# A change to a kernel

A Trainium2 kernel in raw Bass. Each change is traced through the code before it is run; then its result is given, and at the end why.

## The inputs

From the reference program:

~~~python
D_MODEL = 1024
BATCH = 1
SEQ = 256
DEPTH = 1
N_META = 16
CONV_W = D_MODEL // 2
CONV_GROUPS = 8
LRU_W = D_MODEL // 2
LRU_HEADS = 8
D_MIX = CONV_W + LRU_W
D_IN = 2 * CONV_W + 2 * LRU_W
CONV_K = 31
LRU_CONV_K = 4
RG_C = 8.0
N_EXPERTS = 32
TOP_K = 4
D_EXPERT = D_MODEL
SWIGLU_ALPHA = 1.702
SWIGLU_LIMIT = 7.0
NORM_EPS = 1e-6
LN_EPS = 1e-5
kernel_name = "hymba_conformer_rglru_moe_block"
_drawn_inputs = setup_inputs
def setup_inputs(seed: int = 0) -> dict:
    key = jax.random.key(seed)
    ks = jax.random.split(key, 24)
    f32 = jnp.float32
    L = DEPTH
    nrm = lambda k, shape, fan_in: jax.random.normal(k, shape, f32) * (fan_in ** -0.5)
    small = lambda k, shape, s=0.02: jax.random.normal(k, shape, f32) * s
    blk = LRU_W // LRU_HEADS
    u = jax.random.uniform(ks[14], (L, LRU_W), f32, 0.9, 0.999)
    a0 = u ** (1.0 / RG_C)
    lam = jnp.log(a0) - jnp.log1p(-a0)
    return {
        "x": jax.random.normal(ks[0], (BATCH, SEQ, D_MODEL), f32),
        "meta_tokens": jax.random.normal(ks[1], (N_META, D_MODEL), f32),
        "g_mix": 1.0 + small(ks[2], (L, D_MODEL)),
        "w_in": nrm(ks[3], (L, D_MODEL, D_IN), D_MODEL),
        "conv_dw_w": nrm(ks[4], (L, CONV_K, CONV_W), CONV_K),
        "conv_dw_b": small(ks[5], (L, CONV_W)),
        "conv_ln_g": 1.0 + small(ks[6], (L, CONV_W)),
        "conv_ln_b": small(ks[7], (L, CONV_W)),
        "lru_conv_w": nrm(ks[8], (L, LRU_CONV_K, LRU_W), LRU_CONV_K),
        "lru_conv_b": small(ks[9], (L, LRU_W)),
        "lru_wa": nrm(ks[10], (L, LRU_HEADS, blk, blk), blk),
        "lru_ba": small(ks[11], (L, LRU_W)),
        "lru_wx": nrm(ks[12], (L, LRU_HEADS, blk, blk), blk),
        "lru_bx": small(ks[13], (L, LRU_W)),
        "lru_lambda": lam,
        "w_out": nrm(ks[15], (L, D_MIX, D_MODEL), D_MIX),
        "g_ffn": 1.0 + small(ks[16], (L, D_MODEL)),
        "w_router": nrm(ks[17], (L, D_MODEL, N_EXPERTS), D_MODEL),
        "b_router": small(ks[18], (L, N_EXPERTS), 0.01),
        "w_gate_up": nrm(ks[19], (L, N_EXPERTS, D_MODEL, 2 * D_EXPERT), D_MODEL),
        "b_gate_up": small(ks[20], (L, N_EXPERTS, 2 * D_EXPERT)),
        "w_down": nrm(ks[21], (L, N_EXPERTS, D_EXPERT, D_MODEL), D_EXPERT),
        "b_down": small(ks[22], (L, N_EXPERTS, D_MODEL)),
        "g_final": 1.0 + small(ks[23], (D_MODEL,)),
    }
def setup_inputs(seed=0):
    import zlib
    import numpy as np
    out = dict(_drawn_inputs(seed))
    spreads = {}
    factors = {'lru_ba': 14.985, 'lru_bx': 10.75, 'b_gate_up': 5.563, 'b_down': 6.398, 'g_final': 8.45}
    for name, (base, spread) in spreads.items():
        noise = np.random.default_rng([zlib.crc32(name.encode()), seed]).standard_normal(out[name].shape)
        drawn = base * np.exp(spread * noise) if base else spread * noise
        out[name] = __import__('jax').numpy.asarray(drawn.astype(out[name].dtype))
    for name, factor in factors.items():
        out[name] = (out[name] * factor).astype(out[name].dtype)
    return out
~~~

## The kernel

This version passes the check below. Parts that the changes do not touch are left out, as marked.

~~~python
import concourse.bass as bass
from concourse import mybir
from concourse.alu_op_type import AluOpType as ALU
from contextlib import ExitStack
import numpy as np
f32 = mybir.dt.float32
bf16 = mybir.dt.bfloat16
i32 = mybir.dt.int32
ACT = mybir.ActivationFunctionType
AX = mybir.AxisListType
P = 128
D = 1024
KD = D // P
META = 16
SEQ = 256
T = META + SEQ
TT = SEQ // P
CW = 512
CC = CW // P
TAPS = 31
POOL_TAPS = (9, 10, 10, 11)
PROD = 4
LTAPS = 4
NE = 32
TOPK = 4
F2 = 2 * D
SLOTS = 64
EXTRA = SEQ // SLOTS - 1
CAND = EXTRA * NE
XCOLS = 16
ITEMS = NE + XCOLS
# ... lines 32 to 37 stand in the diff
NG = 2 * KD
GP = 4
PK = KD // GP
C_ID, C_TRI, C_SLOT = 0, P, 2 * P
C_TRI96 = 3 * P
C_RR = C_TRI96 + CAND
C_THRB = C_RR + P
C_SEL = C_THRB + P
C_IOTA = C_SEL + NE + 1
C_EID = C_IOTA + XCOLS
# ... lines 48 to 65 left out
def build(nc, x, meta, g_mix, w_in, cdw, cdb, clg, clb, lcw, lcb, lwa, lba, lwx, lbx, lam,
          w_out, g_ffn, w_router, b_router, w_gu, b_gu, w_dn, b_dn, g_final, const, out):
    ctx = ExitStack()
    with ctx:
        def sb(name, cols, dt=f32):
            return ctx.enter_context(nc.sbuf_tensor(name, [P, cols], dt))
        def sem(name):
            return ctx.enter_context(nc.semaphore(name))
        gu_ring = ctx.enter_context(nc.sbuf_tensor("gu_ring", [P, 2, KD, F2], f32))
        dn_odd = ctx.enter_context(nc.sbuf_tensor("dn_odd", [P, KD // 2, D], f32))
        dn_ring = ctx.enter_context(nc.sbuf_tensor("dn_ring", [P, KD, D], f32))
        xh = ctx.enter_context(nc.sbuf_tensor("xh", [P, TT, D], f32))
        reg2 = sb("reg2", KD * T)
        reg3 = sb("reg3", KD * T)
        reg4 = sb("reg4", CC * 302 + T + CC * SEQ + SEQ)
        bgu = sb("bgu", 512)
        tails = sb("tails", 512)
        cst = sb("cst", C_COLS)
        ones = sb("ones", P)
        ones_b, tri_b = sb("ones_b", P, bf16), sb("tri_b", P, bf16)
        colv = sb("colv", CC * NV + NG)
        wr = ctx.enter_context(nc.sbuf_tensor("wr", [P, KD, NE], f32))
        tiny = sb("tiny", 112)
        gffn = sb("gffn", KD)
        ident = cst[:, C_ID:C_ID + P]
        tri = cst[:, C_TRI:C_TRI + P]
# ... lines 92 to 97 stand in the diff
        o += CC * 275
        lru = []
        for _ in range(5):
            lru.append(scr[:, o:o + CC * T].rearrange("p (c t) -> p c t", c=CC))
            o += CC * T
            if len(lru) == 2:
                o = 0
        rg, lu, ltau, li, lr = lru
        metah = gu_ring[0:META, 1, KD - 1, 0:D]
        vrow = gu_ring[0:NV, 1, KD - 2, 0:CW]
# ... lines 108 to 111 left out
        sig = reg4[:, o:o + T]
        o += T
# ... lines 114 to 118 left out
        bdiag = xh[:, 0, :].rearrange("p (c n) -> p c n", c=2 * CC)
        dg = yc[:, 0, :].rearrange("p (t n) -> p t n", t=TT)
        prod = xh[:, 1, :].rearrange("p (i t) -> p i t", i=PROD)
        lamc = tiny[:, 32:36]
        dgm = yc[0:META, 1, 0:META]
        hsq = xh[:, 1, :].rearrange("p (d t) -> p d t", d=4)
        xn = xh
        hT = xT[:, :, META:]
        dn_1 = reg2[:, 0:2 * D].rearrange("p (k n) -> p k n", k=2)
        o = 0
        xgT = reg3[:, 0:512].rearrange("p (k s) -> p k s", k=KD)
        xgn = reg3[:, 512:1024]
        xglu = reg3[:, 1024:1536]
        sigm = reg3[:, 1536:2048]
# ... lines 133 to 180 left out
        ssq = tiny[:, 0:3]
        rstd = tiny[:, 3:6]
        sp2 = tiny[:, 8:12]
        hba, hbx = tiny[:, 40:44], tiny[:, 24:28]
        spt = [tiny[:, 12 + 4 * i:16 + 4 * i] for i in range(4)]
        std2, rstd2 = tiny[:, 28:30], tiny[:, 30:32]
        ssq3, rstd3 = tiny[:, 40:44], tiny[:, 44:46]
        gfin = reg2[:, 0:D]
# ... lines 189 to 192 left out
        bank = [pair[i // 2][:, 512 * (i % 2):512 * (i % 2) + 512] for i in range(4)]
# ... lines 194 to 204 left out
        def col(v, c):
            return colv[:, c * NV + v:c * NV + v + 1]
        def gcol(k):
            return colv[:, CC * NV + k:CC * NV + k + 1]
        id_in, x_in, meta_in = sem("id_in"), [sem("x_in0"), sem("x_in1")], sem("meta_in")
        g_in, lam_in, vec_in, cst_in = sem("g_in"), sem("lam_in"), sem("vec_in"), sem("cst_in")
# ... lines 211 to 218 left out
        gu_used = [sem("gu_used0"), sem("gu_used1")]
        row_in, row_used = [sem(f"row_in{j}") for j in range(GP)], sem("row_used")
        last_in = [sem("last_in0"), sem("last_in1")]
        dn_used = sem("dn_used")
        wout_used = sem("wout_used")
        dv = sem("dve_step")
        bd_zero, wr_ok = sem("bd_zero"), sem("wr_ok")
        set_ok, g_ps, g_ok, vecT, vec_ok = sem("set_ok"), sem("g_ps"), sem("g_ok"), sem("vecT"), sem("vec_ok")
        sq0_ok, ms_ok, rt_ok, dg_ok, rb_ps = sem("sq0_ok"), sem("ms_ok"), sem("rt_ok"), sem("dg_ok"), sem("rb_ps")
        xT_ps, xT_dve, xT_act, uT_ok = sem("xT_ps"), sem("xT_dve"), sem("xT_act"), sem("uT_ok")
# ... lines 229 to 235 stand in the diff
        lns_ok, yn_ok = sem("lns_ok"), sem("yn_ok")
        mixc_ok, mixl_ok, h_ps, h_ok = sem("mixc_ok"), sem("mixl_ok"), sem("h_ps"), sem("h_ok")
        hsq_ok, lgp_ps, lgT_ok, lgn_ps = sem("hsq_ok"), sem("lgp_ps"), sem("lgT_ok"), sem("lgn_ps")
        rt2_ok, rinv2_ok, back_ps, xn_ok = sem("rt2_ok"), sem("rinv2_ok"), sem("back_ps"), sem("xn_ok")
        ex_in, ex_ok, mask_ok, pos_ps = sem("ex_in"), sem("ex_ok"), sem("mask_ok"), sem("pos_ps")
        x_dve, x_pe, fx_ok, q_ok = sem("x_dve"), sem("x_pe"), sem("fx_ok"), sem("q_ok")
        oh_ok, gath_ps, xg_ok = sem("oh_ok"), sem("gath_ps"), sem("xg_ok")
        xgc_ok, xgT_ps = sem("xgc_ok"), sem("xgT_ps")
        first_ps, first_ok, sqs_ok = sem("first_ps"), sem("first_ok"), sem("sqs_ok")
        glu_ok, gu_read, sg_ok, act_ok = sem("glu_ok"), sem("gu_read"), sem("sg_ok"), sem("act_ok")
# ... lines 246 to 264 left out
        def head_slot(odd):
            return (dn_odd[:, :, :] if odd else dn_ring[:, 0:4, :]).rearrange("p k n -> p (k n)")
        def head_part(odd, a, b):
            return (dn_odd if odd else dn_ring)[:, a:b, :].rearrange("p k n -> p (k n)")
        def head_rows(e, a, b):
            return dn_v[e, 0, :, D * a:D * b]
        def quarter_slot(j):
            return dn_ring[:, 4 + 2 * j:6 + 2 * j, :].rearrange("p k n -> p (k n)")
        def quarter_rows(e, j):
            return dn_v[e, 1, :, 2 * D * j:2 * D * (j + 1)]
        def half_slot():
            return dn_ring[:, 4:8, :].rearrange("p k n -> p (k n)")
        vec_rows = [(V_CW, TAPS, cdw[0]), (V_CB, 1, cdb), (V_LG, 1, clg), (V_LB, 1, clb), (V_LW, LTAPS, lcw[0]),
                    (V_LCB, 1, lcb), (V_BA, 1, lba), (V_BX, 1, lbx)]
        block = ctx.enter_context(nc.Block())
        @block.sync
        def _(sp):
# ... lines 282 to 297 left out
            sp.wait_ge(bd_zero, 1)
            for w, src in enumerate((lwa, lwx)):
                s4 = src[0].rearrange("(c h) i j -> h i c j", h=2)
                for h in range(2):
                    sp.dma_start(bdiag[64 * h:64 * h + 64, CC * w:CC * (w + 1), 64 * h:64 * h + 64], s4[h]).then_inc(lruw_in, 16)
# ... lines 303 to 320 left out
            def gu_part(s, e, done, j):
                sp.wait_ge(gu_used[s], done * 2 + (j + 5))
                sp.dma_start(gu_half(s, j), gu_half_rows(e, j)).then_inc(guh_in[s][j], 16)
            def gu_load(s, e, done):
                for j in range(2):
                    gu_part(s, e, done, j)
# ... lines 327 to 329 left out
            def tail_quarter(e, j, done):
                if j:
                    sp.wait_ge(y_ps, done + 1)
                else:
                    sp.wait_ge(dn_used, done * 2 + 2)
                sp.dma_start(quarter_slot(j), quarter_rows(e, j)).then_inc(tail_q[j], 16)
            def tail_quarters(e, done):
                tail_quarter(e, 0, done)
                tail_quarter(e, 1, done)
            def tail(e, done):
                sp.wait_ge(y_ps, done + 1)
                sp.dma_start(half_slot(), dn_v[e, 1]).then_inc(half_in, 16)
            for j in range(GP):
                if j == GP - 1:
# ... lines 344 to 349 stand in the diff
            def first_tail(j):
                if j == 0:
                    sp.wait_ge(wout_used, 3)
                else:
                    sp.wait_ge(h_ps, KD)
                sp.dma_start(quarter_slot(j), quarter_rows(0, j)).then_inc(tail_q[j], 16)
            sp.wait_ge(z_ps, CC + 2)
            second_load(2)
            sp.wait_ge(z_ps, KD)
            second_load(3)
            sp.dma_start(reg2[:, 0:2 * D], quarter_rows(1, 0)).then_inc(tail_q[0], 16)
# ... lines 361 to 427 left out
            for j in range(2):
                sp.dma_start(dn_ring[:, 6 + j, :], dn_v[NE - 1, 1, :, D * (2 + j):D * (3 + j)]).then_inc(last_in[j], 16)
# ... lines 430 to 432 left out
                with sp.Fori(0, n_x) as q:
                    e = sp.value_load(qi[0:1, bass.ds(q, 1)], min_val=0, max_val=NE - 1)
                    gu_load(0, e, q + (NE // 2 - 1))
                    head(e, 0, q + (NE - 1))
                    tail(e, q + (NE - 1))
            for i, (t, b) in enumerate(((0, 0), (0, 1), (1, 1))):
                h = slice(512 * b, 512 * b + 512)
                sp.wait_ge(out_ok, i + 1)
                sp.dma_start(out[0, t * P:(t + 1) * P, h], outb[:, t, h]).then_inc(out_done, 16)
# ... lines 442 to 450 stand in the diff
                for i in range(POOL_TAPS[c]):
                    pool.wait_ge(prod_act, n + 1)
                    if i:
                        pool.wait_ge(sum_pool, n)
                    nc.gpsimd.tensor_tensor(yc[:, c, :], yc[:, c, :], prod[:, n % PROD, :], ALU.add).then_inc(sum_pool, 1)
                    n += 1
            pool.wait_ge(route_in, 48)
            pool.wait_ge(g_ok, 1)
            for k in range(KD):
                ins = nc.gpsimd.tensor_scalar(wr[:, k, :], wr[:, k, :], gcol(KD + k), None, ALU.mult)
            ins.then_inc(wr_ok, 1)
            nc.gpsimd.memset(ones_b[:, :], 1.0).then_inc(tri_ok, 1)
            pool.wait_ge(cst_in, 16)
            nc.gpsimd.tensor_copy(tri_b[:, :], tri).then_inc(tri_ok, 1)
        @block.scalar
        def _(act):
            act.dma_start(metah, meta).then_inc(meta_in, 16)
            for r, row in enumerate((g_mix, g_ffn)):
                act.dma_start(grow[KD * r:KD * (r + 1), :], row[0].rearrange("(k n) -> k n", k=KD)).then_inc(g_in, 16)
            act.dma_start(lamc, lam[0].rearrange("(c p) -> p c", p=P), allow_slow_non_contiguous=True).then_inc(lam_in, 16)
            act.wait_ge(set_ok, 1)
            nc.scalar.activation(tiny[:, 38:39], one_col, ACT.Sqrt)
            act.wait_ge(meta_in, 16)
# ... lines 474 to 491 stand in the diff
                    nc.scalar.activation(out, src, ACT.Copy, scale=col(V_CW + k, c)).then_inc(tap_act, 1)
                else:
                    nc.scalar.activation(out, src, ACT.Identity, scale=col(V_CW, c), bias=col(V_CB, c)).then_inc(tap_act, 1)
            gate_sigmoid(0)
            n = 0
            for c in range(CC):
                act.wait_ge(z_dve, c + 1)
                act.wait_ge(vec_ok, 1)
                first_tap(c, 2, yc[:, c, :])
                for i in range(POOL_TAPS[c]):
# ... lines 502 to 504 left out
                    nc.scalar.activation(prod[:, n % PROD, :], gpad[:, c, META + k:META + k + SEQ], ACT.Copy, scale=col(V_CW + k, c)).then_inc(prod_act, 1)
# ... lines 506 to 511 left out
            def lru_gelu(c):
                act.wait_ge(zg_ps, CC + c + 1)
                nc.scalar.activation(rg[:, c, META:], bank[2 * (c % 2) + 1][:, META:T], ACT.Gelu_apprx_tanh).then_inc(zr_act, 1)
            def lru_rx(c):
                b = 2 * (c % 2)
                act.wait_ge(z_ps, CC + c + 1)
                if c == 0:
                    act.wait_ge(rx_zero, 1)
                nc.scalar.activation(rx[:, c, 3:3 + T], bank[b][:, 0:T], ACT.Copy).then_inc(zx_act, 1)
                act.wait_ge(zx_act, c + 1)
                nc.scalar.activation(lu[:, c, :], rx[:, c, 0:T], ACT.Identity, scale=col(V_LW, c), bias=col(V_LCB, c)).then_inc(tap_act, 1)
# ... lines 523 to 528 left out
            for c in range(CC):
                act.wait_ge(xc_ok, c + 1)
                nc.scalar.activation(lnsq[:, c, :], yc[:, c, :], ACT.Square).then_inc(sq2_ok, 1)
            nc.scalar.activation(tiny[:, 38:39], one_col, ACT.Sqrt)
            lru_rx(2)
            act.wait_ge(var_ps, 1)
            nc.scalar.activation(lnr, bank[5][:, 0:SEQ], ACT.Sqrt, scale=1.0 / CW, bias=ln_eps).then_inc(lns_ok, 1)
            def lru_gate(c):
                act.wait_ge(lg_ps, c + 1)
                nc.scalar.activation(ltau[:, c, :], bank[6 - 2 * (c % 2)][:, 0:T], ACT.Tanh, scale=0.5, bias=hba[:, c:c + 1]).then_inc(lg_act, 1)
                nc.scalar.activation(li[:, c, :], bank[7 - 2 * (c % 2)][:, 0:T], ACT.Tanh, scale=0.5, bias=hbx[:, c:c + 1]).then_inc(lg_act, 1)
                act.wait_ge(lg_act, 3 * c + 1)
# ... lines 541 to 547 stand in the diff
            for c in range(CC):
                act.wait_ge(yn_ok, c + 1)
                nc.scalar.activation(yc[:, c, :], yc[:, c, :], ACT.Silu, bias=col(V_LB, c), scale=col(V_LG, c)).then_inc(mixc_ok, 1)
            lru_gelu(3)
            lru_rx(3)
            for c in range(1, CC):
                lru_gate(c)
            act.wait_ge(lr_act, CC)
            for c in range(0, CC, 2):
                nc.scalar.activation(ltau[:, c:c + 2, :], ltau[:, c:c + 2, :], ACT.Sqrt).then_inc(sq_ok, 1)
            for c in range(CC):
                act.wait_ge(rinv_ok, c + 1)
                nc.scalar.activation(rx[:, c, 0:T], lr[:, c, :], ACT.Identity, scale=2.0, bias=minus_one).then_inc(la_act, 1)
            for d in range(KD):
# ... lines 562 to 564 left out
                nc.scalar.activation(hsq[:, d % 4, :], hT[:, d, :], ACT.Square).then_inc(hsq_ok, 1)
            act.wait_ge(lgn_ps, 1)
            nc.scalar.activation(std2, lgn[:, :, NE], ACT.Sqrt, scale=1.0 / D, bias=eps_col).then_inc(rt2_ok, 1)
            act.wait_ge(rinv2_ok, 1)
            for i, (b, t) in enumerate(((0, 0), (0, 1), (1, 0), (1, 1))):
                act.wait_ge(back_ps, i + 1)
                nc.scalar.activation(xn[:, t, :].rearrange("q (h c p) -> q h c p", h=2, c=4)[:, :, :, 64 * b:64 * b + 64],
                                     accb[t][b][:, :].rearrange("q (p c h) -> q h c p", c=4, h=2), ACT.Copy,
                                     scale=rstd2[:, t:t + 1]).then_inc(xn_ok, 1)
            act.wait_ge(ex_in, 1)
            for t in range(TT):
                nc.scalar.activation(ex[:, t, :], ex[:, t, :], ACT.Exp, scale=rstd2[:, t:t + 1]).then_inc(ex_ok, 1)
            def gather_copy(n):
                act.wait_ge(gath_ps, n)
                nc.scalar.activation(xgn, tb[:, :], ACT.Copy).then_inc(xgc_ok, 1)
            def expert(n):
                act.wait_ge(glu_ok, n + 1)
                nc.scalar.activation(sigm, xglu, ACT.Sigmoid, scale=1.702).then_inc(sg_ok, 1)
                gather_copy(n + 1)
                act.wait_ge(gT_ps, n + 1)
                nc.scalar.activation(gT, gub[1][:, 0:SEQ], ACT.Copy).then_inc(gT_ok, 1)
                act.wait_ge(aT_ps, n + 1)
                nc.scalar.activation(actT, gub[0][:, :], ACT.Copy).then_inc(aT_ok, 1)
                act.wait_ge(y_ps, n + 1)
                nc.scalar.activation(yv, db[:, :], ACT.Copy).then_inc(y_ok, 1)
# ... lines 590 to 592 left out
            def sigmoid(n):
                act.wait_ge(glu_ok, n + 1)
                nc.scalar.activation(sigm, xglu, ACT.Sigmoid, scale=1.702).then_inc(sg_ok, 1)
            def gates_copy(n):
                act.wait_ge(gT_ps, n + 1)
                nc.scalar.activation(gT, gub[1][:, 0:SEQ], ACT.Copy).then_inc(gT_ok, 1)
            def act_copy(n):
                act.wait_ge(aT_ps, n + 1)
                nc.scalar.activation(actT, gub[0][:, :], ACT.Copy).then_inc(aT_ok, 1)
# ... lines 602 to 607 left out
            nc.scalar.activation(last_actT, gub[0][:, :], ACT.Copy).then_inc(aT_ok, 1)
            act.wait_ge(y_ps, NE - 1)
            nc.scalar.activation(yv, db[:, :], ACT.Copy).then_inc(y_ok, 1)
# ... lines 611 to 618 left out
            def square(t):
                nc.scalar.activation(sqb[:, t, :], pair[t][:, :], ACT.Square, accum_out=ssq3[:, t:t + 1]).then_inc(fin_sq, 1)
            def root(t):
                act.wait_ge(fin_sq, t + 1)
                nc.scalar.activation(rstd3[:, t:t + 1], ssq3[:, t:t + 1], ACT.Sqrt, scale=1.0 / D, bias=eps_col).then_inc(rt3_ok, 1)
# ... lines 624 to 631 left out
            nc.scalar.activation(outb[:, 1, 0:512], outb[:, 1, 0:512], ACT.Copy, scale=rstd3[:, 1:2]).then_inc(out_act, 1)
# ... lines 633 to 635 left out
        def _(v):
            step = [0]
            def link(ins):
                step[0] += 1
                ins.then_inc(dv, 1)
                v.wait_ge(dv, step[0])
# ... lines 642 to 646 left out
            V.memset(tiny[:, 36:40], 1.0)
            V.memset(minus_one, -1.0)
            V.memset(eps_col, NEG_EPS)
            V.memset(ln_eps, LN_EPS)
            V.memset(ones[:, :], 1.0)
            V.memset(gpad[:, :, 0:TAPS - 1], 0.0)
            V.memset(ssq[:, 2:3], 1.0).then_inc(set_ok, 1)
            v.wait_ge(set_ok, 1)
            v.wait_ge(g_ps, 1)
            V.tensor_copy(colv[:, CC * NV:], bank[7][:, 512 - NG:512]).then_inc(g_ok, 1)
# ... lines 657 to 701 stand in the diff
                V.tensor_tensor(gpad[:, c, TAPS - 1:TAPS - 1 + T], bank[2 * (c % 2)][:, 0:T], sig, ALU.mult).then_inc(z_dve, 1)
            last = [0, 0]
            def taps(c, first, count):
                for k in range(first, first + count):
                    v.wait_ge(dv, last[k % 2])
                    a = tap_sum(c, k % 2)
                    last[k % 2] = mark(V.scalar_tensor_tensor(a, gpad[:, c, META + k:META + k + SEQ], col(V_CW + k, c), a, ALU.mult, ALU.add))
            def merge(c):
                v.wait_ge(dv, step[0])
                v.wait_ge(sum_pool, sum(POOL_TAPS[:c + 1]))
                link(V.tensor_tensor(yc[:, c, :], tap_sum(c, 0), yc[:, c, :], ALU.add))
                link(V.tensor_tensor(yc[:, c, :], tap_sum(c, 1), yc[:, c, :], ALU.add))
                if c:
                    V.tensor_tensor(lnr, yc[:, 0, :] if c == 1 else lnr, yc[:, c, :], ALU.add).then_inc(yc_ok, 1)
                    v.wait_ge(yc_ok, c)
            glu(0)
            v.wait_ge(z_dve, 1)
            last = [mark(V.tensor_scalar(tap_sum(0, 0), gpad[:, 0, META:META + SEQ], col(V_CW, 0), col(V_CB, 0), ALU.mult, ALU.add)),
                    mark(V.tensor_scalar(tap_sum(0, 1), gpad[:, 0, META + 1:META + 1 + SEQ], col(V_CW + 1, 0), None, ALU.mult))]
            own = [3 + POOL_TAPS[c] for c in range(CC)]
            for c in range(CC):
                if c:
                    v.wait_ge(z_dve, c + 1)
# ... lines 725 to 734 left out
                if c == CC - 1:
                    v.wait_ge(z_ps, CC)
                    V.memset(rx[:, :, 0:3], 0.0).then_inc(rx_zero, 1)
            merge(CC - 1)
            def lru_conv(c):
                v.wait_ge(tap_act, 11 + c)
                for k in range(1, LTAPS):
                    ins = V.scalar_tensor_tensor(lu[:, c, :], rx[:, c, k:k + T], col(V_LW + k, c), lu[:, c, :], ALU.mult, ALU.add)
                    if k < LTAPS - 1:
                        link(ins)
                    else:
                        ins.then_inc(lu_ok, 1)
            def lru_in(c):
                v.wait_ge(lr_act, c + 1)
                V.reciprocal(lr[:, c, :], lr[:, c, :]).then_inc(rinv_ok, 1)
                v.wait_ge(lu_ok, c + 1)
                link(V.scalar_tensor_tensor(li[:, c, :], li[:, c, :], 1.0, lu[:, c, :], ALU.add, ALU.mult))
            def lru_out(c):
                v.wait_ge(sq_ok, c // 2 + 1)
                v.wait_ge(rinv_ok, c + 1)
                link(V.tensor_tensor(ltau[:, c, :], ltau[:, c, :], lr[:, c, :], ALU.mult))
                link(V.memset(ltau[:, c, 0:1], 0.5))
                link(V.tensor_tensor(li[:, c, :], li[:, c, :], ltau[:, c, :], ALU.mult))
                v.wait_ge(la_act, c + 1)
                link(V.tensor_tensor_scan(lu[:, c, :], rx[:, c, 0:T], li[:, c, :], 0.0, ALU.mult, ALU.add))
                v.wait_ge(zr_act, c + 1)
                V.tensor_tensor(mixl[:, c, :], lu[:, c, META:], rg[:, c, META:], ALU.mult).then_inc(mixl_ok, 1)
# ... lines 762 to 767 left out
            for c in range(CC):
                V.scalar_tensor_tensor(yc[:, c, :], bank[4][:, 0:SEQ], -1.0 / CW, yc[:, c, :], ALU.mult, ALU.add).then_inc(xc_ok, 1)
            for c in range(1, CC):
                v.wait_ge(sq2_ok, c + 1)
                V.tensor_tensor(lnr, lnsq[:, 0, :] if c == 1 else lnr, lnsq[:, c, :], ALU.add).then_inc(sqs_ok, 1)
# ... lines 773 to 775 left out
            link(V.reciprocal(lnr, lnr))
# ... lines 777 to 787 left out
            link(V.memset(restart, 1.0))
            link(V.memset(two(restart, NE + 1)[:, :, 0], 0.0))
# ... lines 790 to 793 left out
            for d in range(KD):
                v.wait_ge(h_ps, d + 1)
                V.tensor_tensor(hT[:, d, :], hacc(d), hT[:, d, :], ALU.add).then_inc(h_ok, 1)
            for b in range(4):
                ins = V.tensor_copy(selt[b * NE:(b + 1) * NE, 0:NE], ident[b * NE:(b + 1) * NE, b * NE:(b + 1) * NE])
            link(ins)
            def select(n):
                V.tensor_scalar(selb, ones[:, 0:SLOTS], selt[:, bass.ds(n, 1)], None, ALU.mult).then_inc(selb_ok, 1)
# ... lines 802 to 806 left out
            for t in range(TT):
                link(V.scalar_tensor_tensor(lg[:, t, :], brow, std2[:, t:t + 1], lgn[:, t, 0:NE], ALU.mult, ALU.add))
            for t in range(TT):
                link(V.max(mx[:, t, :], lg[:, t, :]))
            V.reciprocal(rstd2, std2).then_inc(rinv2_ok, 1)
            v4 = mx[:, :, TOPK - 1:TOPK].to_broadcast([P, TT, NE])
            link(V.tensor_tensor(gt[:, :, :], lg[:, :, :], v4, ALU.is_gt))
            link(V.tensor_tensor(eq, lg[:, :, :], v4, ALU.is_equal))
            link(V.tensor_reduce(cnt, gt[:, :, :], axis=AX.X, op=ALU.add))
            link(V.tensor_tensor_scan(ceqf, restart, eqf, 0.0, ALU.mult, ALU.add))
            link(V.scalar_tensor_tensor(eq, ceq, float(TOPK), eq, ALU.is_le, ALU.mult))
            V.tensor_tensor(mask[:, :, :], gt[:, :, :], eq, ALU.add).then_inc(mask_ok, 1)
# ... lines 819 to 822 left out
            link(V.scalar_tensor_tensor(post[:, :, 0:NE], pos_v, 1.0, mask[:, :, :], ALU.add, ALU.mult))
# ... lines 824 to 839 left out
            link(V.tensor_tensor(ex[:, :, :], ex[:, :, :], mask[:, :, :], ALU.mult))
            link(V.tensor_reduce(den[:, :, 0], ex[:, :, :], axis=AX.X, op=ALU.add))
            link(V.reciprocal(den[:, :, :], den[:, :, :]))
            link(V.tensor_tensor(gatet[:, :, 0:NE], ex[:, :, :], den[:, :, 0:1].to_broadcast([P, TT, NE]), ALU.mult))
# ... lines 844 to 852 left out
            def expert(n, s, freed, between=None, more=True):
# ... lines 854 to 861 left out
                def half(a, b):
                    return a.rearrange("p (k q) -> p k q", k=4)[:, :, 64 * b:64 * b + 64]
                for b in range(2):
                    glu_v = gub[b][:, :].rearrange("p (q k two) -> p two k q", k=4, two=2)
                    ins = V.tensor_scalar(half(xglu, b), glu_v[:, 0], 7.0, None, ALU.min)
                ins.then_inc(glu_ok, 1)
                for b in range(2):
                    glu_v = gub[b][:, :].rearrange("p (q k two) -> p two k q", k=4, two=2)
                    ins = V.tensor_scalar(half(lin, b), glu_v[:, 1], 7.0, -7.0, ALU.min, ALU.max)
# ... lines 871 to 873 left out
                V.scalar_tensor_tensor(lin, lin, 1.0, xglu, ALU.add, ALU.mult).then_inc(dv, 1)
# ... lines 875 to 882 left out
            def two_experts(g, **first):
                expert(g * 2, 1, freed_after(g), **first)
# ... lines 885 to 929 left out
            def inverse(t):
                v.wait_ge(rt3_ok, t + 1)
                V.reciprocal(rstd3[:, t:t + 1], rstd3[:, t:t + 1]).then_inc(inv3_ok, 1)
# ... lines 933 to 944 left out
        def _(pe):
            mm = nc.tensor.matmul
            def keep_busy(b, n):
                for _ in range(n):
                    mm(b[:, 0:P], ones[:, :], ones[:, :], start=True, stop=True)
# ... lines 950 to 953 left out
            nc.tensor.transpose(bank[7][:, 512 - NG:512], grow, ident[0:NG, 0:NG]).then_inc(g_ps, 1)
            pe.wait_ge(meta_in, 16)
            for k in range(KD):
                if k == KD - 1:
                    pe.wait_ge(g_ok, 1)
                nc.tensor.transpose(bank[k][:, 0:META], metah[:, k * P:(k + 1) * P], ident[0:META, 0:META])
            for t in range(TT):
                pe.wait_ge(x_in[t], 16)
                for k in range(KD):
# ... lines 963 to 974 stand in the diff
                if 2 <= p < CC + 2:
                    if b:
                        pe.wait_ge(zg_act, p - 1)
                    else:
                        pe.wait_ge(z_dve, p - 1)
                if p >= CC + 2:
                    if b:
                        pe.wait_ge(zr_act, p - CC - 1)
                    else:
                        pe.wait_ge(zx_act, p - CC - 1)
                w = gu_ring[:, 0, p, :].rearrange("p (k b n) -> p k b n", k=KD, b=2)
# ... lines 986 to 993 stand in the diff
                    ins.then_inc(z_ps, 1)
            def lru_gates(c):
                pe.wait_ge(lu_ok, c + 1)
                if c == 1:
                    pe.wait_ge(lns_ok, 1)
                if c > 1:
                    pe.wait_ge(lg_act, 3 * c - 4)
                mm(bank[6 - 2 * (c % 2)][:, 0:T], bdiag[:, c, :], lu[:, c, :], start=True, stop=True)
                mm(bank[7 - 2 * (c % 2)][:, 0:T], bdiag[:, CC + c, :], lu[:, c, :], start=True, stop=True).then_inc(lg_ps, 1)
            def out_proj(k, d):
                m = mixl[:, k - CC, :] if k >= CC else yc[:, k, :]
                return mm(hacc(d), dn_ring[:, k, d * P:(d + 1) * P], m, start=(k == 0 and d < 4), stop=(k == KD - 1), skip_group_check=True)
            for p in range(KD):
# ... lines 1007 to 1012 stand in the diff
                if p == CC + 2:
                    pe.wait_ge(yc_ok, CC - 1)
                    mm(bank[4][:, 0:SEQ], ones[:, :], lnr, start=True, stop=True).then_inc(mean_ps, 1)
                if p == KD - 1:
                    lru_gates(1)
                z_half(p, 0)
                if p == CC + 2:
                    pe.wait_ge(sqs_ok, CC - 1)
                    mm(bank[5][:, 0:SEQ], ones[:, :], lnr, start=True, stop=True).then_inc(var_ps, 1)
# ... lines 1022 to 1039 left out
            def logits(i):
                pe.wait_ge(h_ok, 2 * i + 2)
                for j in range(2):
                    mm(bank[4][64 * j:64 * j + NE, 0:SEQ], wr[:, 2 * i + j, :], hT[:, 2 * i + j, :], start=(i == 0), stop=(i == 3))
                pe.wait_ge(hsq_ok, 2 * i + 2)
                for j in range(2):
                    ins = mm(bank[4][64 * j + NE:64 * j + 2 * NE, 0:SEQ], ones[:, 0:NE], hsq[:, (2 * i + j) % 4, :], start=(i == 0), stop=(i == 3))
                ins.then_inc(lgp_ps, 1)
            def turned_back(t, b, chunks=range(4)):
                for j in chunks:
                    d = 4 * b + j
                    ins = mm(accb[t][b][:, j * P:(j + 1) * P], hT[:, d, t * P:(t + 1) * P], ident, start=(j == 0), stop=True, skip_group_check=True)
# ... lines 1052 to 1067 left out
            for t in range(TT):
                ins = mm(lgn[:, t, :], lgT[:, t * P:(t + 1) * P], cst[:, C_SEL:C_SEL + NE + 1], start=(t == 0), stop=True, skip_group_check=True)
# ... lines 1070 to 1076 left out
            mm(bank[6][:, 0:NE], tri_b[:, :], mask[:, 0, :], start=True, stop=True)
            mm(bank[6][:, NE:2 * NE], ones_b[:, :], mask[:, 0, :], start=False, stop=False, skip_group_check=True)
            mm(bank[6][:, NE:2 * NE], tri_b[:, :], mask[:, 1, :], start=False, stop=True, skip_group_check=True).then_inc(pos_ps, 1)
            def bias(n):
                pe.wait_ge(selb_ok, n + 1)
                for b in range(2):
                    for h in range(2):
                        r = slice(32 * (2 * b + h), 32 * (2 * b + h) + NE)
                        mm(gub[b][64 * h:64 * h + 64, :], selb[r, :], bgu[r, :], start=True, stop=False)
            def gather(n, after):
                pe.wait_ge(oh_ok, after)
                for t in range(TT):
                    for h in range(2):
                        ins = mm(tb[64 * h:64 * h + 64, :], onehot[:, t, :], xn[:, t, 512 * h:512 * h + 512],
# ... lines 1091 to 1097 left out
            def first_gather(i):
                for h in range(2):
                    for t in range(TT):
                        ins = mm(first_part(i)[:, SLOTS * h:SLOTS * (h + 1)], xn[:, t, 512 * h + P * i:512 * h + P * (i + 1)],
                                 onehot[:, t, :], start=(h == 0 and t == 0), stop=True, skip_group_check=True)
# ... lines 1103 to 1108 left out
            def counts():
                for b in range(EXTRA):
                    for t in range(TT):
                        ins = mm(db[b * NE:(b + 1) * NE, 0:1], mask[:, t, :], ones_b[:, 0:1], start=(t == 0), stop=(t == TT - 1))
# ... lines 1113 to 1120 left out
            def combine(n, last=False, tiles=range(TT)):
                pe.wait_ge(y_ok, n + 1)
                for t in tiles:
                    for h in range(2):
                        ins = mm(accb[t][h][:, :], gT[64 * h:64 * h + 64, t * P:(t + 1) * P], yv[64 * h:64 * h + 64, :],
                                 start=False, stop=True, skip_group_check=True)
                        if last:
                            ins.then_inc(bd_ps, 1)
            def gate_up(n, s, loads, before, hooks=(), halves=False, freed=4, rows_out=False, rows_in=False):
# ... lines 1130 to 1135 left out
                for j in range(KD):
# ... lines 1137 to 1146 left out
                    for b in range(2):
                        for h in range(2):
                            ins = mm(gub[b][64 * h:64 * h + 64, :], xgT[:, j, :],
# ... lines 1150 to 1167 left out
            def down(n, odd, heads, tails, quarters=False, last=False, moved=False, split=None, hooks=(), a=actT, out=db):
                pe.wait_ge(aT_ok, n + 1)
                for k in range(KD):
# ... lines 1171 to 1181 left out
                    w = dn_1[:, k - 4, :] if moved and k in (4, 5) else (dn_odd if odd and k < 4 else dn_ring)[:, k, :]
                    at = (k % 4) * P + (k // 4) * SLOTS
                    for h in range(2):
                        ins = mm(out[64 * h:64 * h + 64, :], a[:, at:at + SLOTS], w[:, 512 * h:512 * h + 512],
# ... lines 1186 to 1206 left out
            def list_places():
                pe.wait_ge(x_dve, 1)
                pe.wait_ge(y_ok, LIST * 2)
                mm(db[c9, 1:2], cst[c9, C_TRI96:C_TRI96 + CAND], fx[c9, 0:1], start=True, stop=True).then_inc(x_pe, 1)
            def wait_list():
                pe.wait_ge(x_dve, 3)
            def add_b_down():
                pe.wait_ge(tail_in, 32)
                for t in range(TT):
                    for b in range(2):
                        r = slice(64 + 32 * b, 96 + 32 * b)
                        mm(accb[t][b][:, :], gateT[r, t * P:(t + 1) * P], tails[r, :],
                           start=False, stop=True, skip_group_check=True)
            def list_counts():
                pe.wait_ge(x_dve, 2)
                pe.wait_ge(y_ok, LIST * 2 + 1)
                for t in range(TT):
                    nc.tensor.transpose(tb[0:NE, t * P:(t + 1) * P], post[:, t, 0:NE], ident)
                    for r in (slice(64, 96), top32):
                        mm(tb[r, SEQ + t * P:SEQ + (t + 1) * P], gatet[:, t, 0:NE], ident, start=True, stop=True)
                mm(db[0:NE, 0:XCOLS], cst[c9, C_RR:C_RR + NE], sel96, start=True, stop=True)
                mm(db[top32, 0:XCOLS], cst[c9, C_RR:C_RR + NE], sel96, start=True, stop=True)
                mm(db[:, XCOLS:2 * XCOLS], cst[c9, C_RR:C_RR + P], sel96, start=True, stop=True)
                mm(db[0:1, 2 * XCOLS:3 * XCOLS], cst[c9, C_EID:C_EID + 1], sel96, start=True, stop=True)
                mm(db[0:1, 3 * XCOLS:3 * XCOLS + 1], fx[c9, 0:1], ones[c9, 0:1], start=True, stop=True).then_inc(x_pe, 1)
            def list_tables():
                pe.wait_ge(y_ok, LIST * 2 + 2)
                for t in range(TT):
                    ts = slice(t * XCOLS, (t + 1) * XCOLS)
                    mm(db[:, ts], postT[:, t * P:(t + 1) * P], sel32, start=True, stop=False)
                    mm(db[:, ts], cst[c9, C_THRB:C_THRB + P], sel96, start=False, stop=True)
                    ins = mm(tb[:, ts], gateT[top32, t * P:(t + 1) * P], sel32b, start=True, stop=True)
# ... lines 1239 to 1242 left out
            def gain_rows():
                pe.wait_ge(gfin_in, 16)
                pe.wait_ge(y_ok, LIST * 2 + 3)
                for b, out in ((0, db), (1, tb)):
                    ins = mm(out[:, :], ident[NE:NE + 2, NE + b:NE + b + 1].to_broadcast([2, P]), gfin_rows, start=True, stop=True)
# ... lines 1248 to 1250 left out
            def two_experts(g, first=None, then=None):
                expert(g * 2, 1, g - 2, g * 2 - 1, g + 1, g * 2 - 5, halves=True, **(first or {}))
# ... lines 1253 to 1292 left out
def kernel(**inputs):
# ... lines 1294 to 1306 left out
    out = nc.dram_tensor("out_0", (1, SEQ, D), _mybir.dt.float32, kind="ExternalOutput").ap()
# ... lines 1308 to 1310 left out
~~~

## The check

Each version is built for the chip and then run in the instruction-level simulator with its race detector on. The run must end, and the outputs must be finite and agree with the reference within bounds. A version can fail by a data race, a semaphore race, a deadlock, NaN or inf, wrong values, a read of memory that it has not written, or a refusal by the build. The simulator fills memory that was never written with NaN and refuses most reads of bytes that still belong to an earlier tile.

## Change 1, to the kernel above

~~~diff
--- before.py
+++ after.py
@@ -32,6 +32,7 @@
 TURN = 10
 LIST = 7
 FINE = 6
+SP_EXP, SP_DONE = 3, 24
 NEG_EPS, LN_EPS = 1e-6, 1e-5
 V_CW, V_CB, V_LG, V_LB, V_LW, V_LCB, V_BA, V_BX = 0, 31, 32, 33, 34, 38, 39, 40
 NV = 41
@@ -92,6 +93,10 @@
         slot_no = cst[:, C_SLOT:C_SLOT + P]
         uT = reg2[:, :].rearrange("p (k t) -> p k t", k=KD)
         xT = reg3[:, :].rearrange("p (k t) -> p k t", k=KD)
+        early = dn_odd[:, :, :].rearrange("p k n -> p (k n)")
+        xg = early[:, 0:KD * T].rearrange("p (k t) -> p k t", k=KD)
+        rb = early[:, KD * T:(KD + 1) * T]
+        gate0 = early[:, (KD + 1) * T:(KD + 2) * T]
         scr = gu_ring[:, 0, 0:4, :].rearrange("p a b -> p (a b)")
         o = 2 * F2
         rx = scr[:, o:o + CC * 275].rearrange("p (c t) -> p c t", c=CC)
@@ -229,7 +234,7 @@
         zg_ps, z_ps, zg_act, z_dve, zx_act, zr_act = (sem(n) for n in ("zg_ps", "z_ps", "zg_act", "z_dve", "zx_act", "zr_act"))
         tap_act, rx_zero = sem("tap_act"), sem("rx_zero")
         prod_act, sum_pool = sem("prod_act"), sem("sum_pool")
-        sp_act, sp_dve = sem("sp_act"), sem("sp_dve")
+        sp_act, sp_pool = sem("sp_act"), sem("sp_pool")
         lu_ok, lg_ps, lg_act, lr_act, la_act = sem("lu_ok"), sem("lg_ps"), sem("lg_act"), sem("lr_act"), sem("la_act")
         sq_ok, rinv_ok = sem("sq_ok"), sem("rinv_ok")
         yc_ok, mean_ps, xc_ok, sq2_ok, var_ps = (sem(n) for n in ("yc_ok", "mean_ps", "xc_ok", "sq2_ok", "var_ps"))
@@ -344,6 +349,8 @@
                     sp.wait_ge(xT_ps, KD)
                     sp.wait_ge(vecT, 1)
                 sp.dma_start(gu_slot(1, j), gu_rows(0, j)).then_inc(gu_in[1][j], 16)
+            sp.wait_ge(z_dve, 1)
+            sp.wait_ge(z_ps, 1)
             sp.dma_start(head_slot(1), dn_head(1)).then_inc(head_in[1], 16)
             def second_load(j):
                 sp.dma_start(gu_slot(0, j), gu_rows(1, j)).then_inc(gu_in[0][j], 16)
@@ -442,9 +449,35 @@
             sp.wait_ge(out_done, 32 * TT)
         @block.gpsimd
         def _(pool):
+            G = nc.gpsimd
+            done = [0]
+            def after(ins):
+                done[0] += 1
+                ins.then_inc(sp_pool, 1)
+                pool.wait_ge(sp_pool, done[0])
+            pool.wait_ge(lam_in, 16)
+            after(G.tensor_scalar(spt[3], lamc, -1.0, 0.0, ALU.mult, ALU.max))
+            after(G.tensor_scalar(spt[2], lamc, 0.0, None, ALU.max))
+            after(G.tensor_tensor(spt[0], spt[3], spt[2], ALU.add))
             pool.wait_ge(xT_ps, KD)
-            pool.wait_ge(ms_ok, 1)
-            nc.gpsimd.memset(bdiag[:, :, :], 0.0).then_inc(bd_zero, 1)
+            pool.wait_ge(dg_ok, 1)
+            G.memset(bdiag[:, :, :], 0.0).then_inc(bd_zero, 1)
+            pool.wait_ge(sp_act, 2)
+            after(G.tensor_tensor(spt[1], spt[1], spt[2], ALU.mult))
+            after(G.tensor_tensor(spt[2], spt[1], spt[1], ALU.mult))
+            after(G.tensor_scalar(spt[0], spt[2], 1.0 / 17, None, ALU.mult))
+            for d in (15, 13, 11, 9, 7, 5, 3):
+                after(G.tensor_scalar(spt[0], spt[0], 1.0 / d, None, ALU.add))
+                after(G.tensor_tensor(spt[0], spt[0], spt[2], ALU.mult))
+            after(G.tensor_scalar(spt[0], spt[0], 2.0, 2.0, ALU.mult, ALU.add))
+            after(G.tensor_tensor(spt[0], spt[0], spt[1], ALU.mult))
+            after(G.tensor_tensor(spt[0], spt[0], spt[3], ALU.add))
+            after(G.tensor_scalar(sp2, spt[0], 2.0, None, ALU.mult))
+            assert done[0] == SP_DONE
+            pool.wait_ge(vec_ok, 1)
+            for b, half in ((V_BA, hba), (V_BX, hbx)):
+                ins = G.tensor_scalar(half, colv[:, 0:CC * NV].rearrange("p (c n) -> p c n", c=CC)[:, :, b], 0.5, None, ALU.mult)
+            ins.then_inc(vec_ok, 1)
             n = 0
             for c in range(CC):
                 pool.wait_ge(tap_act, 3 * c - 1 if c else 1)
@@ -474,18 +507,31 @@
             nc.scalar.activation(reg3[0:META, 0:D], metah, ACT.Square, accum_out=ssq[0:META, 2:3]).then_inc(sq0_ok, 1)
             act.wait_ge(x_in[1], 16)
             nc.scalar.activation(reg2[:, D:2 * D], xh[:, 1, :], ACT.Square, accum_out=ssq[:, 1:2]).then_inc(sq0_ok, 1)
+            def scaled_x(k):
+                act.wait_ge(xT_ps, k + 1)
+                nc.scalar.activation(xg[:, k, :], bank[k][:, 0:T], ACT.Copy, scale=gcol(k)).then_inc(xT_act, 1)
+            def raw_x(k):
+                nc.scalar.activation(xT[:, k, :], bank[k][:, 0:T], ACT.Copy).then_inc(xT_act, 1)
+            act.wait_ge(g_ok, 1)
+            scaled_x(1)
+            raw_x(1)
+            scaled_x(3)
             act.wait_ge(ms_ok, 1)
             nc.scalar.activation(rstd, rstd, ACT.Sqrt).then_inc(rt_ok, 1)
-            for k in range(1, KD, 2):
-                act.wait_ge(xT_ps, k + 1)
-                nc.scalar.activation(xT[:, k, :], bank[k][:, 0:T], ACT.Copy).then_inc(xT_act, 1)
-            act.wait_ge(sp_dve, 1)
+            scaled_x(5)
+            scaled_x(7)
+            raw_x(3)
+            act.wait_ge(sp_pool, SP_EXP)
             nc.scalar.activation(spt[1], spt[0], ACT.Exp, scale=-1.0).then_inc(sp_act, 1)
+            raw_x(5)
+            raw_x(7)
             def gate_sigmoid(c):
-                act.wait_ge(zg_ps, c + 1)
                 if c:
+                    act.wait_ge(zg_ps, c + 1)
                     act.wait_ge(z_dve, c)
-                nc.scalar.activation(sig, bank[2 * (c % 2) + 1][:, 0:T], ACT.Sigmoid).then_inc(zg_act, 1)
+                else:
+                    act.wait_ge(sq0_ok, 4)
+                nc.scalar.activation(sig, bank[2 * (c % 2) + 1][:, 0:T] if c else gate0, ACT.Sigmoid).then_inc(zg_act, 1)
             def first_tap(c, k, out):
                 src = gpad[:, c, META + k:META + k + SEQ]
                 if k:
@@ -541,7 +587,7 @@
                 nc.scalar.activation(ltau[:, c, :], ltau[:, c, :], ACT.Tanh, scale=sp2[:, c:c + 1], bias=sp2[:, c:c + 1]).then_inc(lg_act, 1)
                 act.wait_ge(lg_act, 3 * c + 3)
                 nc.scalar.activation(lr[:, c, :], ltau[:, c, :], ACT.Identity, bias=one_col).then_inc(lr_act, 1)
-            act.wait_ge(sp_dve, 2)
+            act.wait_ge(sp_pool, SP_DONE)
             act.wait_ge(vec_ok, 2)
             nc.scalar.activation(tiny[:, 38:39], one_col, ACT.Silu)
             lru_gate(0)
@@ -657,45 +703,47 @@
             v.wait_ge(x_in[0], 16)
             V.tensor_tensor_reduce(out=reg2[:, 0:D], in0=xh[:, 0, :], in1=xh[:, 0, :], scale=1.0, scalar=0.0,
                                    op0=ALU.mult, op1=ALU.add, accum_out=ssq[:, 0:1]).then_inc(sq0_ok, 1)
+            def scaled_x(k):
+                v.wait_ge(xT_ps, k + 1)
+                V.tensor_scalar(xg[:, k, :], bank[k][:, 0:T], gcol(k), None, ALU.mult).then_inc(xT_dve, 1)
+            def raw_x(k):
+                V.tensor_copy(xT[:, k, :], bank[k][:, 0:T]).then_inc(xT_dve, 1)
+            v.wait_ge(g_ok, 1)
+            scaled_x(0)
+            raw_x(0)
             v.wait_ge(sq0_ok, 3)
             V.tensor_scalar(rstd, ssq, 1.0 / D, NEG_EPS, ALU.mult, ALU.add).then_inc(ms_ok, 1)
+            for k in (2, 4, 6):
+                scaled_x(k)
             v.wait_ge(rt_ok, 1)
             link(V.reciprocal(rstd, rstd))
             V.tensor_scalar(dgm, ident[0:META, 0:META], rstd[0:META, 2:3], None, ALU.mult)
             V.tensor_scalar(dg[:, 0, :], ident, rstd[:, 0:1], None, ALU.mult)
             V.tensor_scalar(dg[:, 1, :], ident, rstd[:, 1:2], None, ALU.mult).then_inc(dg_ok, 1)
-            for k in range(0, KD, 2):
-                v.wait_ge(xT_ps, k + 1)
-                V.tensor_copy(xT[:, k, :], bank[k][:, 0:T]).then_inc(xT_dve, 1)
-            v.wait_ge(g_ok, 1)
+            for k in (2, 4, 6):
+                raw_x(k)
+            def normed_x(k):
+                if k % 2:
+                    v.wait_ge(xT_act, (1, 3, 4, 5)[k // 2])
+                else:
+                    v.wait_ge(xT_dve, (1, 3, 4, 5)[k // 2])
+                V.tensor_tensor(uT[:, k, :], xg[:, k, :], rb, ALU.mult).then_inc(uT_ok, 1)
             v.wait_ge(rb_ps, 1)
-            for k in range(KD):
-                if k % 2:
-                    v.wait_ge(xT_act, k // 2 + 1)
-                else:
-                    v.wait_ge(xT_dve, k // 2 + 1)
-                V.scalar_tensor_tensor(uT[:, k, :], xT[:, k, :], gcol(k), bank[3][:, 0:T], ALU.mult, ALU.mult).then_inc(uT_ok, 1)
-            v.wait_ge(lam_in, 16)
-            link(V.tensor_scalar(spt[3], lamc, -1.0, 0.0, ALU.mult, ALU.max))
-            link(V.tensor_scalar(spt[2], lamc, 0.0, None, ALU.max))
-            V.tensor_tensor(spt[0], spt[3], spt[2], ALU.add).then_inc(sp_dve, 1)
+            link(V.tensor_copy(rb, bank[3][:, 0:T]))
             v.wait_ge(sp_act, 1)
             link(V.tensor_scalar(spt[2], spt[1], 2.0, None, ALU.add))
-            link(V.reciprocal(spt[2], spt[2]))
-            link(V.tensor_tensor(spt[1], spt[1], spt[2], ALU.mult))
-            link(V.tensor_tensor(spt[2], spt[1], spt[1], ALU.mult))
-            link(V.tensor_scalar(spt[0], spt[2], 1.0 / 17, None, ALU.mult))
-            for d in (15, 13, 11, 9, 7, 5, 3):
-                link(V.scalar_tensor_tensor(spt[0], spt[0], 1.0 / d, spt[2], ALU.add, ALU.mult))
-            link(V.scalar_tensor_tensor(spt[0], spt[0], 1.0, spt[1], ALU.add, ALU.mult))
-            link(V.scalar_tensor_tensor(spt[0], spt[0], 2.0, spt[3], ALU.mult, ALU.add))
-            V.tensor_scalar(sp2, spt[0], 2.0, None, ALU.mult).then_inc(sp_dve, 1)
+            V.reciprocal(spt[2], spt[2]).then_inc(sp_act, 1)
+            normed_x(0)
+            normed_x(1)
+            v.wait_ge(zg_ps, 1)
+            V.tensor_tensor(gate0, bank[1][:, 0:T], rb, ALU.mult).then_inc(sq0_ok, 1)
+            for k in range(2, KD):
+                normed_x(k)
             v.wait_ge(vecT, 1)
             V.tensor_copy(colv[:, 0:CC * NV], bank[7][:, 0:CC * NV]).then_inc(vec_ok, 1)
+            v.wait_ge(zg_act, 1)
+            link(V.tensor_tensor(sig, sig, rb, ALU.mult))
             v.wait_ge(vec_ok, 1)
-            for b, half in ((V_BA, hba), (V_BX, hbx)):
-                ins = V.tensor_scalar(half, colv[:, 0:CC * NV].rearrange("p (c n) -> p c n", c=CC)[:, :, b], 0.5, None, ALU.mult)
-            ins.then_inc(vec_ok, 1)
             def glu(c):
                 v.wait_ge(zg_act, c + 1)
                 v.wait_ge(z_ps, c + 1)
@@ -963,12 +1011,13 @@
                     ins = nc.tensor.transpose(bank[k][:, META + t * P:META + (t + 1) * P], xh[:, t, k * P:(k + 1) * P], ident)
                     if t == TT - 1:
                         ins.then_inc(xT_ps, 1)
-            pe.wait_ge(dg_ok, 1)
-            pe.wait_ge(xT_act, 2)
-            mm(bank[3][:, 0:META], ones[0:META, :], dgm, start=True, stop=True)
-            for t in range(TT):
-                ins = mm(bank[3][:, META + t * P:META + (t + 1) * P], ones[:, :], dg[:, t, :], start=False, stop=True, skip_group_check=True)
-            ins.then_inc(rb_ps, 1)
+            def spread_rstd():
+                pe.wait_ge(dg_ok, 1)
+                pe.wait_ge(xT_act, 6)
+                mm(bank[3][:, 0:META], ones[0:META, :], dgm, start=True, stop=True)
+                for t in range(TT):
+                    ins = mm(bank[3][:, META + t * P:META + (t + 1) * P], ones[:, :], dg[:, t, :], start=False, stop=True, skip_group_check=True)
+                ins.then_inc(rb_ps, 1)
             def z_half(p, b):
                 pe.wait_ge(win_in[p][b], 16)
                 first = b
@@ -986,8 +1035,17 @@
                 t0 = META if b and p >= CC else 0
                 for k in range(KD):
                     if p == 0 and first:
-                        pe.wait_ge(uT_ok, k + 1)
-                    ins = mm(bank[2 * (p % 2) + b][:, t0:T], w[:, k, b, :], uT[:, k, t0:], start=(k == 0), stop=(k == KD - 1))
+                        if k == 0:
+                            pe.wait_ge(xT_act, 2)
+                        if k % 2:
+                            pe.wait_ge(xT_act, (1, 3, 4, 5)[k // 2])
+                        else:
+                            pe.wait_ge(xT_dve, (2, 3, 4, 5)[k // 2])
+                    if p == 1 and first and k == 0:
+                        pe.wait_ge(uT_ok, KD)
+                    ins = mm(bank[2 * (p % 2) + b][:, t0:T], w[:, k, b, :], (uT if p else xg)[:, k, t0:], start=(k == 0), stop=(k == KD - 1))
+                    if p == 0 and first and k == 4:
+                        spread_rstd()
                 if first:
                     ins.then_inc(zg_ps, 1)
                 else:
@@ -1007,6 +1065,7 @@
                 z_half(p, 1)
                 if p == 0:
                     pe.wait_ge(vec_in, 16 * 8)
+                    pe.wait_ge(xT_act, KD)
                     for c in range(CC):
                         ins = nc.tensor.transpose(bank[7][:, c * NV:(c + 1) * NV], vrow[:, c * P:(c + 1) * P], ident[0:NV, 0:NV])
                     ins.then_inc(vecT, 1)
~~~

### Trace

1. Hunks in order.
 - Constants `SP_EXP, SP_DONE = 3, 24`.
 - Views `early`, `xg`, `rb`, `gate0` over `dn_odd`.
 - Semaphore `sp_dve` becomes `sp_pool`.
 - SP: `head_slot(1)` load now waits `z_dve` 1 and `z_ps` 1.
 - Pool: most of the softplus chain on `spt`, `sp2`, `hba`, `hbx`; the `bdiag` memset waits `dg_ok`.
 - ACT: `scaled_x`/`raw_x` for odd k, into `xg` and `xT` (reg3); `gate_sigmoid(0)` reads `gate0`; the gates wait `sp_pool`.
 - DVE: `scaled_x`/`raw_x` for even k, `rb`, `gate0`, `normed_x`, in-place `sig * rb`.
 - PE: `spread_rstd` moves into `z_half(0,1)`; p = 0 uses `xg`; new waits on `xT_act`, `xT_dve`, `uT_ok`.

2. Space in `early`: `dn_odd` has 4 x 1024 = 4096 columns and (KD+2) x T = 10 x 272 = 2720 are used. In bounds, with no new allocation.

3. Counts of the x copies. ACT issues scaled1, raw1, scaled3, scaled5, scaled7, raw3, raw5, raw7, so `xT_act` runs 1 to 8. The table (1,3,4,5) matches scaled 1, 3, 5, 7. DVE issues scaled0, raw0, scaled2, scaled4, scaled6, raw2, raw4, raw6; PE's (2,3,4,5) covers scaled 0, 2, 4, 6, with 2 also covering raw0. `normed_x(0)` uses 1, which suffices for xg 0. The counts hold.

4. PSUM reuse. `z_half(0,1)` writes bank 1 after `xT_act` 2 (raw1 done). `z_half(0,0)` writes bank 0, cleared by the earlier `xT_dve` 2. `spread_rstd` writes bank 3 after `xT_act` 6, which is raw3. At p = 1, banks 3 and 2 are written after `uT_ok` KD, which follows DVE's copy of bank 3 into `rb` and raw2. Bank 7 takes the vec transposes after `xT_act` 8, raw7. The group in bank 1 stays open while bank 3 gets its `start=True`; the Trainium skill's PSUM page says a `first_mm` clears only its own bank's bits, so the open sum survives. The bank-1 write at p = 2 waits `zg_act` 1, which follows DVE's `gate0` read through `sq0_ok` 4. No bank conflict here.

5. Values at p = 0. `gate0` = bank 1 x rb, then sigmoid into `sig`, then `sig` x rb, then `glu(0)` multiplies raw bank 0 by it. That equals (z x rb) x sigmoid(gate x rb). The in-place update follows `zg_act` 1, and `gate_sigmoid(1)` waits `z_dve` 1 before overwriting `sig`. Correct.

6. Pool chain. Counts: 3, then 2, 1, 14 and 4, total 24, equal to `SP_DONE`. Formula: (2s+2) x spt1 + spt3 equals the former 2(s+1)spt1 + spt3. Every dependent step waits on `sp_pool`. `hbx` is tiny 24:28, the same columns as `spt[3]`; the last read of `spt[3]` has been awaited before `hbx` is written. `sp_act` reaches 2 only by DVE's increment, after DVE itself waited for 1. `vec_ok` goes 1 (DVE) then 2 (Pool, after waiting 1). All operands are in SBUF, so Pool's lack of a PSUM port does not matter. Sound.

7. Could a cycle form? ACT's wait for `sp_pool` 3 needs only `lam_in`, from a DMA on ACT's own queue ahead of it. PE in mid `z_half(0,1)` needs `dg_ok`, which needs `rt_ok`, then `ms_ok`, then `sq0_ok` 3; none needs PE past `xT_ps`. `sq0_ok` 4 needs `zg_ps` 1, which PE reaches after k = 7. SP's new waits need `z_half(0,*)` and `glu(0)`; the weight loads in lines 282 to 320 are partly left out, but they precede the new wait. No cycle in the printed lines.

8. Reuse of `dn_odd` by the `head_slot(1)` DMA. `z_ps` 1 follows both halves' reads of `xg`. `z_dve` 1 follows DVE's `normed_x`, the `rb` reads and ACT's `gate0` read. Closed by the two new `sp.wait_ge` lines.

9. Moved writes: `raw_x` writes `xT`, the view of `reg3`. Who else touches `reg3` at this point? ACT has `nc.scalar.activation(reg3[0:META, 0:D], metah, ACT.Square, accum_out=ssq[0:META, 2:3]).then_inc(sq0_ok, 1)`, a discard output covering partitions 0 to 15, columns 0 to 1023. `raw_x(0)` writes `xT[:, 0, :]`, columns 0 to 271 on all 128 partitions. They overlap on 16 partitions x 272 columns, and the writers are different engines.

10. Is there an order? Before the change, DVE's xT copies came after `v.wait_ge(sq0_ok, 3)` and `v.wait_ge(rt_ok, 1)`, so ACT's square was done. Now the DVE order is `v.wait_ge(g_ok, 1)`, `scaled_x(0)`, `raw_x(0)`, and only then `v.wait_ge(sq0_ok, 3)`. The waits ahead of `raw_x(0)` are `set_ok`, `g_ps`, `x_in[0]`, `g_ok` and `xT_ps` 1.

11. Could one of those imply the square indirectly? `xT_ps` 1 comes from PE after `meta_in`, `x_in[0]` and `x_in[1]`, plus `g_ok` for k = 7. ACT's square itself waits on `set_ok` and `meta_in`; its sole increment is `sq0_ok`. The ACT work before it increments nothing except through DMAs issued earlier. PE and ACT both start from `meta_in`, in parallel. A few PE lines (950 to 953) are left out, but they stand before PE's wait on `meta_in`, and the square's only signal is `sq0_ok`, whose printed waits are on DVE and ACT. So no path orders the square's write before `raw_x(0)`. In practice PE also waits for two large x tiles, so the square probably lands first, but that is timing. The skill's overview says engines run in parallel and synchronise only through semaphores.

12. If the orders reversed, the square would leave squared meta values in `xT` chunk 0, later used as the residual. The likely timing keeps the numbers right; the accesses are still unordered.

13. Neighbouring cases. `raw_x(1)` on ACT writes columns 272 to 543, also under the square, with only the in-order queue between them. `raw_x(2)` and later on DVE follow `rt_ok`. In `reg2`, ACT's second square writes columns 1024 to 2047, while `uT` is written only after `rb_ps`, which follows `sq0_ok` 3. The `bdiag` memset over `xh[:, 0]` follows `dg_ok` and `xT_ps` 8, so DVE's square and the transposes have read it. Of DVE's raw copies, only `raw_x(0)` is exposed.

14. Weighing: counts, values, banks and deadlock all close. What remains between engines is a write-after-write on `reg3[0:16, 0:272]` between ACT's meta square and DVE's `raw_x(0)`, unordered on every schedule. The forecast is that the race detector reports this pair. The doubt left is whether it judges by ordering or only by observed overlap.

Verdict before the run: it fails with a data race (chance of passing: 14 in 100).

### Result

The version failed with a data race.

~~~text
RaceCondition: Single-core race (core 0)
WRITE(reg3) without proper synchronization with prior op WRITE(reg3) which is Activation instruction #6, but this WRITE is only synchronized with Activation instructions through #0.
Prior Instruction I-715 : ACT Activation wait:S[meta_in]>=16 out=[dt.float32@reg3_set:[[2176, 16], [1, 1024]], dt.float32@tiny_set+2:[[112, 16], [1, 1]]] in=[dt.float32@gu_ring_set+30720:[[32768, 16], [1, 1024]], 0, 1, 0] func=ActivationFunctionType.Square  update:S[sq0_ok]++1
Current Instruction I-1071 : DVE TensorCopy out=[dt.float32@reg3_set:[[2176, 128], [1, 272]]] in=[dt.float32@bank0_set:[[1024, 128], [1, 272]]]  update:S[xT_dve]++1
~~~

## Trying a fix

Steps 9 to 11 found this: I-715 is ACT's meta square, I-1071 DVE's `raw_x(0)`, synchronized only through Activation #0, not #6. `raw_x(0)` needs `sq0_ok` 3 first. ACT's `raw_x(1)` overwrites reg3 columns of the same square without a completion wait, so it needs one too.

~~~diff
--- before.py
+++ after.py
@@ -515,4 +515,5 @@
             act.wait_ge(g_ok, 1)
             scaled_x(1)
+            act.wait_ge(sq0_ok, 3)
             raw_x(1)
             scaled_x(3)
@@ -711,6 +712,6 @@
             v.wait_ge(g_ok, 1)
             scaled_x(0)
+            v.wait_ge(sq0_ok, 3)
             raw_x(0)
-            v.wait_ge(sq0_ok, 3)
             V.tensor_scalar(rstd, ssq, 1.0 / D, NEG_EPS, ALU.mult, ALU.add).then_inc(ms_ok, 1)
             for k in (2, 4, 6):
~~~

Three increments of `sq0_ok` precede both raw copies, so count 3 includes the meta square. None of the three needs either copy, so no cycle forms. The fourth follows `zg_ps` 1, which PE reaches only after `xT_act` 2, so it is ordered after ACT's new wait. All copy counts stay the same. The remaining risk is a second fault hidden by the first, in the left-out lines or in the Pool chain. Chance of passing: 82 in 100.

The patched version passed the check.

The run bears out the missing order that the tries name; the patched version was not run on a chip. The moved `v.wait_ge(sq0_ok, 3)` cures the fault. ACT's added wait before `raw_x(1)` was not tested alone, so its need is not proven. DVE's `raw_x(0)` now waits for ACT's two squares, and ACT's `raw_x(1)` for its own two squares and DVE's sum; the rest of the change stays. The square's throw-away output is another place to mend.

## Why change 1 failed

The deciding rule is in the message and in the Trainium skill's overview: engines run in parallel, and semaphores order them. A throw-away output is a write like any other. In the passing kernel `v.wait_ge(sq0_ok, 3)` and `v.wait_ge(rt_ok, 1)` stood ahead of DVE's copies into `xT`. A chip could be harmed: a late square would leave squared meta values in the residual. The likely timing avoids it (not run).

The trace in hindsight. The forecast was right, and by the true cause. Steps 9 to 11 decided it and hold.

Recounted: the copy counts, the Pool total 3 + 3 + 14 + 4 = 24 and the 2720 columns of `early`. Among DVE's raw copies step 13 is right that `raw_x(0)` alone is exposed, since `raw_x(2)` and later follow `rt_ok`. For ACT's `raw_x(1)` it named only the in-order queue. The patched version adds a wait there as well, so no run tells whether the queue alone would have been accepted.

The result settles step 14's doubt: the checker reported missing order. Step 7 rested partly on left-out weight loads, and step 11 leaned on left-out PE lines before `meta_in`; the message confirms step 11, and the patched version, which ran to its end, bears out step 7.

To carry over. When a copy is moved ahead of a wait, list every earlier writer of its destination, throw-away outputs of accumulating instructions included, and check that some remaining wait or explicit drain still covers each one.
